# Transformer block with SSD and gated-delta mixers, adaptive normalisation and FFN

A Trainium2 kernel in Tile, and a series of changes to it. Each change is traced through the code, then its result is given.

The kernel splits weights and activations into high and low `F32R` parts, and `mm3` sums three products per tile in PSUM. Projections of the `hhi` and `hlo` tiles run through `proj`, most of them through `conv`, and through `silu`, and are spilled to DRAM tiles such as `xt_d`, `kT_d` and `gate_d`. Python generators emit the work in steps: `weave` interleaves projection steps with the SSD steps, and a loop over `hg` then runs `gdn_chain`, `gdn_prep`, projections, gates and `gdn_finish` for four head pairs. After that `out_part`, the normalisation and the FFN build the output. Tile derives the waits between conflicting reads and writes from the order in which the code reads and writes each tile, and a tag's slots limit how many of its tiles are open at once.

## The inputs

The reference program's inputs, by name, type and shape:

~~~text
x: float32 [1, 512, 1024]
c: float32 [1, 1024]
ctx: float32 [1, 256, 1024]
c_ctx: float32 [1024]
w_ada: float32 [1, 1024, 6144]
b_ada: float32 [1, 6144]
w_in: float32 [1, 1024, 6720]
conv_w_ssd: float32 [1, 5, 1536]
conv_b_ssd: float32 [1, 1536]
dt_bias_ssd: float32 [1, 2, 16]
a_log_ssd: float32 [1, 2, 16]
d_skip_ssd: float32 [1, 16]
norm_w_ssd: float32 [1, 1024]
conv_w_gdn: float32 [1, 5, 3072]
dt_bias_gdn: float32 [1, 2, 8]
a_log_gdn: float32 [1, 2, 8]
norm_w_gdn: float32 [1, 128]
w_out: float32 [1, 2048, 1024]
ln1_g: float32 [1, 1024]
ln1_b: float32 [1, 1024]
w_ffn_gate: float32 [1, 1024, 2816]
w_ffn_up: float32 [1, 1024, 2816]
w_ffn_down: float32 [1, 2816, 1024]
ln2_g: float32 [1, 1024]
ln2_b: float32 [1, 1024]
~~~

## The kernel

This version passes the check below. Parts that the changes do not touch are left out, as marked.

~~~python
import math
from contextlib import ExitStack
from itertools import chain
import concourse.bass as bass
import concourse.tile as tile
from concourse import mybir
from concourse._compat import with_exitstack
F32 = mybir.dt.float32
F32R = mybir.dt.float32r
AF = mybir.ActivationFunctionType
ALU = mybir.AluOpType
AX = mybir.AxisListType
D = 1024
SEQ = 512
CTX = 256
TOK = SEQ + CTX
KD = D // 128
DFF = 2816
KF = DFF // 128
BIG = 3.0e38
ALPHA = 2.0 ** 0.25
LN_EPS = 1e-5
RMS_EPS = 1e-6
Z0, XBC0, DT0, QKV0, GATE0, B0, A0 = 0, 1024, 2560, 2592, 5664, 6688, 6704
P_, Q_ = 0, 1
LAT_PAIRS = [(j, 7 - j) for j in range(4)]
CTX_PAIRS = [(0, 3), (1, 2)]
STEPS = [(P_, 4), (P_, 5), (Q_, 5), (Q_, 4), (P_, 0), (P_, 1), (P_, 2), (P_, 3), (Q_, 3), (Q_, 2), (Q_, 1), (Q_, 0)]
# ... lines 29 to 34 left out
):
    nc = tc.nc
    V, S, G, T = nc.vector, nc.scalar, nc.gpsimd, nc.tensor
    if dump is None:
        def dump(name, ap):
            pass
    const = ctx.enter_context(tc.tile_pool(name="const", bufs=1))
    wp = ctx.enter_context(tc.tile_pool(name="wp", bufs=2))
    dram = ctx.enter_context(tc.tile_pool(name="dram", bufs=1, space=bass.MemoryType.DRAM))
    mmps = ctx.enter_context(ExitStack())
    psm = mmps.enter_context(tc.tile_pool(name="psm", bufs=3, space=bass.MemoryType.PSUM))
    psa = mmps.enter_context(tc.tile_pool(name="psa", bufs=1, space=bass.MemoryType.PSUM))
    pst_ = mmps.enter_context(tc.tile_pool(name="pst_", bufs=1, space=bass.MemoryType.PSUM))
    psc = mmps.enter_context(tc.tile_pool(name="psc", bufs=1, space=bass.MemoryType.PSUM))
    def pa(shape, name):
        return psa.tile(shape, F32, tag="pa", name=name)
    def ptp(shape, name):
        return pst_.tile(shape, F32, tag="tp", name=name)
    def pch(shape, name, tag):
        return psc.tile(shape, F32, tag=tag, name=name)
    ident = const.tile([128, 128], F32, name="ident")
# ... lines 56 to 58 left out
    def tri(name, val_keep, fill, n, upper, pool=const):
        t = pool.tile([128, n], F32, name=name)
        G.memset(t, val_keep)
        G.affine_select(out=t, in_=t, compare_op=ALU.is_ge, fill=fill, base=0,
                        pattern=[[1 if upper else -1, n]], channel_multiplier=-1 if upper else 1)
        return t
    grd_f = tri("grd_f", 0.0, -BIG, 128, True)
    grd_b = tri("grd_b", 0.0, -BIG, 128, False)
    ones = const.tile([128, 128], F32, name="ones")
    grd64 = const.tile([128, 2, 64], F32, name="grd64")
    grdA = const.tile([128, 64], F32, name="grdA")
# ... lines 70 to 76 left out
    below = const.tile([128, 128], mybir.dt.uint8, name="below")
    V.tensor_scalar(out=below, in0=grd_f, scalar1=0.0, scalar2=None, op0=ALU.is_lt)
    mhalf = const.tile([128, 64], F32, name="mhalf")
# ... lines 80 to 82 left out
    hpool = hstack.enter_context(tc.tile_pool(name="hp", bufs=1, side="right"))
    hhi = hpool.tile([128, KD, TOK], F32R, name="hhi")
    hlo = hpool.tile([128, KD, TOK], F32R, name="hlo")
    mod = const.tile([128, 16, 2], F32, name="mod")
    vecs = const.tile([128, 272], F32, name="vecs")
# ... lines 88 to 94 left out
    with tc.tile_pool(name="setup", bufs=1) as sp:
        c16 = sp.tile([16, 128], F32, name="c16")
# ... lines 97 to 99 left out
        for k in range(KD):
            w = sp.tile([128, 2048], F32, tag="wa", bufs=6, name="wa")
            nc.sync.dma_start(out=w, in_=w_ada[0, k * 128:(k + 1) * 128, 0:2048])
            wa.append(w)
        xin = sp.tile([128, 6, D], F32, name="xin")
# ... lines 105 to 107 left out
        rows = sp.tile([128, 3, 128], F32, name="rows")
# ... lines 109 to 122 left out
        xT = sp.tile([128, KD, TOK], F32, name="xT")
        for k in range(KD):
            pt = psm.tile([128, 512], F32, tag="mm", name="pt")
            pt2 = psm.tile([128, 256], F32, tag="mm", name="pt2")
# ... lines 127 to 131 left out
        sil = sp.tile([128, 16], F32, name="sil")
        s16 = sp.tile([16, 128], F32, name="s16")
# ... lines 134 to 137 left out
        silc = const.tile([128, 8], F32, name="silc")
# ... lines 139 to 144 left out
        arow = sp.tile([128, 512], F32, name="arow")
# ... lines 146 to 156 left out
        for k in range(KD):
            h32 = sp.tile([128, TOK], F32, tag="h32", bufs=3, name="h32")
# ... lines 159 to 165 left out
    def load(src, kt=KD, n=128):
        w = wp.tile([128, kt, n], F32, tag="raw", bufs=3, name="raw")
        nc.sync.dma_start(out=w, in_=src)
        return w
    def split(raw, lo_eng):
        kt = raw.shape[1]
        n = raw.shape[2]
        hi = wp.tile([128, kt, n], F32R, tag="hi", bufs=2, name="hi")
        lo = wp.tile([128, kt, n], F32R, tag="lo", bufs=2, name="lo")
        S.copy(out=hi, in_=raw)
        lo_eng.tensor_tensor(out=lo, in0=raw, in1=hi.bitcast(F32), op=ALU.subtract)
        return hi, lo
    def mm3(ps, hi, lo, a_hi, a_lo, kt, first=True, last=True):
        for k in range(kt):
            T.matmul(ps, hi[:, k, :], a_hi[k], start=(first and k == 0), stop=False)
            T.matmul(ps, hi[:, k, :], a_lo[k], start=False, stop=False)
            T.matmul(ps, lo[:, k, :], a_hi[k], start=False, stop=(last and k == kt - 1))
    def win(c0, n):
        return w_in[0].rearrange("(k p) c -> p k c", p=128)[:, :, c0:c0 + n]
    h_lat = ([hhi[:, k, 0:SEQ] for k in range(KD)], [hlo[:, k, 0:SEQ] for k in range(KD)])
    h_ctx = ([hhi[:, k, SEQ:TOK] for k in range(KD)], [hlo[:, k, SEQ:TOK] for k in range(KD)])
    def proj(raw, with_ctx, lo_eng=G):
        hi, lo = split(raw, lo_eng)
        pl = psm.tile([128, SEQ], F32, tag="mm", name="pl")
        mm3(pl, hi, lo, *h_lat, KD)
        pcx = None
        if with_ctx:
            pcx = psm.tile([128, CTX], F32, tag="mm", name="pcx")
            mm3(pcx, hi, lo, *h_ctx, KD)
        return pl, pcx
    cv = hstack.enter_context(tc.tile_pool(name="cv", bufs=2, side="right"))
    ssd_stack = ctx.enter_context(ExitStack())
    sd = ssd_stack.enter_context(tc.tile_pool(name="sd", bufs=1))
    yT_d = dram.tile([16, 128, SEQ], F32, name="yT_d")
    def permuted(op, dst, src, with_ctx, dctx=None, sctx=None):
        d = dst[:, 0:SEQ].rearrange("p (c t) -> p c t", t=64)
        s = src[:, 0:SEQ].rearrange("p (c t) -> p c t", t=64)
        op(d[:, 0:8:2, :], s[:, 0:4, :])
        for cc in range(4, 8):
            op(d[:, 2 * (7 - cc) + 1, :], s[:, cc, :])
        if with_ctx:
            d = dst[:, SEQ:TOK].rearrange("p (c t) -> p c t", t=64)
            s = src[:, SEQ:TOK].rearrange("p (c t) -> p c t", t=64)
            op(d[:, 0:4:2, :], s[:, 0:2, :])
            op(d[:, 3, :], s[:, 2, :])
            op(d[:, 1, :], s[:, 3, :])
    def conv(pl, pcx, w5, bias):
        acc = cv.tile([128, TOK], F32, tag="acc", name="acc")
# ... lines 214 to 227 left out
    def silu(out, in_):
        S.activation(out=out, in_=in_, func=AF.Silu)
    def to_tok(srcT, nt, evac):
        for t0 in range(0, nt, 4):
            n = min(4, nt - t0)
            pt = ptp([128, n, 128], "ptok")
            for t in range(n):
                T.transpose(pt[:, t, :], srcT[:, (t0 + t) * 128:(t0 + t + 1) * 128], ident)
            evac(t0, n, pt)
    bT_d = dram.tile([2, 128, TOK], F32, name="bT_d")
    cT_d = dram.tile([2, 128, SEQ], F32, name="cT_d")
    bt_d = dram.tile([2, 128, 6, 128], F32, name="bt_d")
    xt_d = dram.tile([2, 128, 6, 512], F32, name="xt_d")
    zt_d = dram.tile([2, 128, 4, 512], F32, name="zt_d")
    def spill_tok(srcT, nt, dst_d):
        dst = cv.tile([128, 6, 128], F32, tag="dst", name="dst")
        to_tok(srcT, nt, lambda t0, n, p: S.copy(out=dst[:, t0:t0 + n, :], in_=p))
        nc.scalar.dma_start(out=dst_d, in_=dst[:, 0:nt, :])
    def ssd_proj(g):
        pl, pcx = proj(load(win(XBC0 + 1024 + 128 * g, 128)), True)
        m = 8 + g
        bT = cv.tile([128, TOK], F32, tag="chT", name="bT")
        silu(bT, conv(pl, pcx, cw_ssd[:, :, m], cb_ssd[:, m:m + 1]))
        nc.scalar.dma_start(out=bT_d[g], in_=bT)
        spill_tok(bT, 6, bt_d[g])
        yield
        pl, pcx = proj(load(win(XBC0 + 1280 + 128 * g, 128)), False)
        m = 10 + g
        cT = cv.tile([128, TOK], F32, tag="chT", name="cT")[:, 0:SEQ]
        silu(cT, conv(pl, None, cw_ssd[:, :, m], cb_ssd[:, m:m + 1])[:, 0:SEQ])
        nc.scalar.dma_start(out=cT_d[g], in_=cT)
        yield
        for i in range(4):
            m = 4 * g + i
            pl, pcx = proj(load(win(XBC0 + 128 * m, 128)), True)
            xsT = cv.tile([128, TOK], F32, tag="chT", name="xsT")
            silu(xsT, conv(pl, pcx, cw_ssd[:, :, m], cb_ssd[:, m:m + 1]))
            spill_tok(xsT, 6, xt_d[g, :, :, i * 128:(i + 1) * 128])
            yield
    def z_proj(g):
        for i in range(4):
            pl, _ = proj(load(win(Z0 + 512 * g + 128 * i, 128)), False)
            zT = cv.tile([128, TOK], F32, tag="chT", name="zT")[:, 0:SEQ]
            silu(zT, pl)
            spill_tok(zT, 4, zt_d[g, :, :, i * 128:(i + 1) * 128])
            yield
    def ssd_load(g, pool):
        r = {"xtok": pool.tile([128, 6, 512], F32, name="xtok"), "bT": pool.tile([128, TOK], F32, name="bT"),
             "cT": pool.tile([128, SEQ], F32, name="cT"), "btok": pool.tile([128, 6, 128], F32, name="btok")}
        for nm, src in (("btok", bt_d), ("xtok", xt_d), ("bT", bT_d), ("cT", cT_d)):
            nc.sync.dma_start(out=r[nm], in_=src[g])
        return r
    def b3(ap, n):
        return ap.unsqueeze(2).to_broadcast([ap.shape[0], ap.shape[1], n])
    def ssd_states(g, r):
        xtok, btok, bT, cT = r["xtok"], r["btok"], r["bT"], r["cT"]
        hs = slice(8 * g, 8 * g + 8)
        x4 = xtok.rearrange("p t (h c) -> p t h c", h=8)
        cbt = r["cbt"] = sd.tile([128, 4, 128], F32, tag="cbt", name="cbt")
        pcb = pa([128, 4, 128], "pcb")
        for t in range(4):
            T.matmul(pcb[:, t, :], bT[:, t * 128:(t + 1) * 128], cT[:, t * 128:(t + 1) * 128], start=True, stop=True)
        S.copy(out=cbt, in_=pcb)
        cbd = sd.tile([128, 4], F32, tag="cbd", name="cbd")
        cf = sd.tile([128, 4, 8], F32, tag="cf", name="cf")
        for t in range(4):
            jk = sd.tile([128, 128], F32, tag="jk", name="jk")
            V.tensor_tensor(out=jk, in0=cbt[:, t, :], in1=ident, op=ALU.mult)
            S.activation(out=jk, in_=jk, func=AF.Copy, accum_out=cbd[:, t:t + 1])
        V.tensor_tensor(out=cf, in0=dtc[:, 0:4, 16 + 8 * g:24 + 8 * g], in1=b3(cbd, 8), op=ALU.mult)
        V.tensor_tensor(out=cf, in0=cf, in1=bcv[:, 96 + 8 * g:104 + 8 * g].unsqueeze(1).to_broadcast([128, 4, 8]), op=ALU.add)
        yacc = r["yacc"] = sd.tile([128, 4, 512], F32, tag="yacc", name="yacc")
        for t in range(4):
            G.tensor_tensor(out=yacc[:, t, :].rearrange("p (h c) -> p h c", h=8), in0=x4[:, t], in1=b3(cf[:, t, :], 64), op=ALU.mult)
        cur = [None, None]
        orders = ([4, 5, 0, 1, 2, 3], [5, 4, 3, 2, 1, 0])
        for i in range(6):
            for d in range(2):
                t = orders[d][i]
                if t < 4:
                    po = pch([128, 512], "po", "c0")
                    T.matmul(po, cT[:, t * 128:(t + 1) * 128], cur[d], start=True, stop=True)
                    yo = sd.tile([128, 512], F32, tag="yo", bufs=2, name="yo")
                    V.tensor_tensor(out=yo.rearrange("p (h c) -> p h c", h=8), in0=po.rearrange("p (h c) -> p h c", h=8),
                                    in1=b3(eacs[:, d, t, hs], 64), op=ALU.mult)
                    G.tensor_tensor(out=yacc[:, t, :], in0=yacc[:, t, :], in1=yo, op=ALU.add)
                if i == 5:
                    continue
                xw = sd.tile([128, 512], F32, tag="xw", bufs=2, name="xw")
                V.tensor_tensor(out=xw.rearrange("p (h c) -> p h c", h=8), in0=x4[:, t],
                                in1=b3(wdt[:, d, t, hs], 64), op=ALU.mult)
                pst = pch([128, 512], "pst", "c1")
                T.matmul(pst, btok[:, t, :], xw, start=True, stop=True)
                new = sd.tile([128, 512], F32, tag=f"st{d}", bufs=2, name="state")
                if cur[d] is None:
                    S.copy(out=new, in_=pst)
                else:
                    V.tensor_tensor(out=new.rearrange("p (h c) -> p h c", h=8),
                                    in0=cur[d].rearrange("p (h c) -> p h c", h=8),
                                    in1=b3(decs[:, d, t, hs], 64), op=ALU.mult)
                    V.tensor_tensor(out=new, in0=new, in1=pst, op=ALU.add)
                cur[d] = new
            yield
    def ssd_intra(g, r):
        cbt, yacc = r["cbt"], r["yacc"]
        x4 = r["xtok"].rearrange("p t (h c) -> p t h c", h=8)
        hs = slice(8 * g, 8 * g + 8)
        msk = below.unsqueeze(1).to_broadcast([128, 8, 128])
        for t in range(4):
            rows_ = []
            for d in range(2):
                rb = sd.tile([128, 8, 128], F32, tag=f"rb{d}", bufs=2, name="rb")
                nc.sync.dma_start(out=rb.rearrange("p h l -> p (h l)"),
                                  in_=a_d[d, t, hs, :].rearrange("h l -> (h l)").unsqueeze(0).to_broadcast([128, 1024]))
                rows_.append(rb)
            rf, rb = rows_
            for j in range(8):
                S.activation(out=rf[:, j, :], in_=rf[:, j, :], func=AF.Identity, bias=nacs[:, t, 8 * g + j:8 * g + j + 1])
            G.tensor_tensor(out=rb, in0=rb, in1=b3(acs[:, 1, t, hs], 128), op=ALU.subtract)
            V.copy_predicated(rf, msk, rb)
            S.activation(out=rf, in_=rf, func=AF.Exp)
            V.tensor_tensor(out=rf, in0=rf, in1=cbt[:, t, :].unsqueeze(1).to_broadcast([128, 8, 128]), op=ALU.mult)
            G.tensor_tensor(out=rb, in0=rf, in1=b3(dtc[:, t, 16 + 8 * g:24 + 8 * g], 128), op=ALU.mult)
            for j in range(8):
                S.activation(out=rf[:, j, :], in_=rf[:, j, :], func=AF.Copy, scale=dtc[:, t, 8 * g + j:8 * g + j + 1])
            V.copy_predicated(rf, msk, rb)
            pd = pch([128, 512], "pd", "pD")
            for j in range(8):
                T.matmul(pd[:, j * 64:(j + 1) * 64], rf[:, j, :], x4[:, t, j, :], start=True, stop=True)
            V.tensor_tensor(out=yacc[:, t, :], in0=yacc[:, t, :], in1=pd, op=ALU.add)
            yield
    def ssd_finish(g, r):
        yacc = r["yacc"]
        zt = sd.tile([128, 4, 512], F32, tag="zt", name="zt")
        nc.sync.dma_start(out=zt, in_=zt_d[g])
        ss = sd.tile([128, 4], F32, tag="ss", name="ss")
        for t in range(4):
            G.tensor_tensor(out=yacc[:, t, :], in0=yacc[:, t, :], in1=zt[:, t, :], op=ALU.mult)
            S.activation(out=zt[:, t, :], in_=yacc[:, t, :], func=AF.Square, accum_out=ss[:, t:t + 1])
        V.tensor_scalar(out=ss, in0=ss, scalar1=1.0 / 512, scalar2=RMS_EPS, op0=ALU.mult, op1=ALU.add)
        G.tensor_tensor(out=ss, in0=ss, in1=mhalf[:, 0:4], op=ALU.pow)
        for t in range(4):
            V.tensor_scalar(out=yacc[:, t, :], in0=yacc[:, t, :], scalar1=ss[:, t:t + 1], scalar2=None, op0=ALU.mult)
        for i in range(4):
            py = pa([128, 4, 128], "py")
            for t in range(4):
                T.transpose(py[:, t, :], yacc[:, t, i * 128:(i + 1) * 128], ident)
            py = py.rearrange("p t c -> p (t c)")
            w = nw_ssd[:, 4 * g + i:4 * g + i + 1]
            yT = sd.tile([128, SEQ], F32, tag="yT", bufs=2, name="yT")
            S.activation(out=yT, in_=py, func=AF.Copy, scale=w)
            nc.scalar.dma_start(out=yT_d[4 * g + i], in_=yT)
    o_d = dram.tile([4, 128, 4, 2, 128], F32, name="o_d")
    ssq = const.tile([128, 8, 4], F32, name="ssq")
    ssk = const.tile([128, 8, 6], F32, name="ssk")
    def perm_silu(acc, dlat, dctx):
        a = acc[:, 0:SEQ].rearrange("p (c t) -> p c t", t=64)
        silu(dlat[:, :, 0, :], a[:, 0:4, :])
        for cc in range(4, 8):
            silu(dlat[:, 7 - cc, 1, :], a[:, cc, :])
        if dctx is not None:
            a = acc[:, SEQ:TOK].rearrange("p (c t) -> p c t", t=64)
            silu(dctx[:, :, 0, :], a[:, 0:2, :])
            silu(dctx[:, 1, 1, :], a[:, 2, :])
            silu(dctx[:, 0, 1, :], a[:, 3, :])
    def halves(t):
        return t.rearrange("p j (f t) -> p j f t", f=2)
    def pairs_to_tok(src, n, evac):
        pt = ptp([128, n, 128], "pkt")
        for j in range(n):
            T.transpose(pt[:, j, :], src[:, j, :], ident)
        evac(pt)
    kT_d = dram.tile([8, 128, 6, 128], F32, name="kT_d")
    qT_d = dram.tile([8, 128, 4, 128], F32, name="qT_d")
    kt_d = dram.tile([8, 128, 6, 128], F32, name="kt_d")
    vt_d = dram.tile([8, 128, 6, 128], F32, name="vt_d")
    gate_d = dram.tile([8, 128, 4, 128], F32, name="gate_d")
    def gdn_proj(hg):
        for i in range(2):
            h = 2 * hg + i
            for nm, m in (("k", 8 + h), ("v", 16 + h), ("q", h)):
                pl, pcx = proj(load(win(QKV0 + 128 * m, 128)), nm != "q")
                acc = conv(pl, pcx, cw_gdn[:, :, m], None)
                src = cv.tile([128, 6, 128], F32, tag="chT", name="src")
                perm_silu(acc, halves(src[:, 0:4, :]), None if nm == "q" else halves(src[:, 4:6, :]))
                if nm == "q":
                    nc.scalar.dma_start(out=qT_d[h], in_=src[:, 0:4, :])
                    def ev(pt):
                        for j in range(4):
                            jk = cv.tile([128, 128], F32, tag="junk", bufs=1, name="jk")
                            S.activation(out=jk, in_=pt[:, j, :], func=AF.Square, accum_out=ssq[:, h, j:j + 1])
                    pairs_to_tok(src, 4, ev)
                else:
                    dst = cv.tile([128, 6, 128], F32, tag="dst", name="dst")
                    pairs_to_tok(src[:, 0:4, :], 4, lambda pt: S.copy(out=dst[:, 0:4, :], in_=pt))
                    pairs_to_tok(src[:, 4:6, :], 2, lambda pt: S.copy(out=dst[:, 4:6, :], in_=pt))
                    if nm == "k":
                        nc.scalar.dma_start(out=kT_d[h], in_=src)
                        for j in range(6):
                            jk = cv.tile([128, 128], F32, tag="junk", bufs=1, name="jk")
                            S.activation(out=jk, in_=dst[:, j, :], func=AF.Square, accum_out=ssk[:, h, j:j + 1])
                    nc.scalar.dma_start(out=(kt_d if nm == "k" else vt_d)[h], in_=dst)
                yield
    def gdn_load(hg):
        r = {"k": gp.tile([128, 2, 6, 128], F32, tag="kl", bufs=2, name="kl"),
             "q": gp.tile([128, 2, 4, 128], F32, tag="ql", bufs=2, name="ql")}
        nc.sync.dma_start(out=r["k"], in_=kT_d[2 * hg:2 * hg + 2].rearrange("h p j t -> p h j t"))
        nc.sync.dma_start(out=r["q"], in_=qT_d[2 * hg:2 * hg + 2].rearrange("h p j t -> p h j t"))
        return r
    def gdn_prep(hg, r):
# ... lines 438 to 440 left out
        r2 = gd.tile([128, 2, 6], F32, tag="r2", bufs=2, name="r2")
# ... lines 442 to 445 left out
        c1 = gd.tile([128, 2, 2, 6], F32, tag="c1", bufs=2, name="c1")
        ee = gd.tile([128, 2, 2, 6], F32, tag="ee", bufs=2, name="ee")
        cn = gd.tile([128, 2, 2, 6], F32, tag="cn", bufs=2, name="cn")
# ... lines 449 to 458 left out
        er = gd.tile([24, 128], F32, tag="er", name="er")
        S.copy(out=er, in_=pe)
        e_d = dram.tile([2, 24, 64], F32, tag="e_d", bufs=2, name="e_d")
        for hf in range(2):
            nc.scalar.dma_start(out=e_d[hf], in_=er[:, 64 * hf:64 * hf + 64])
        at = gd.tile([128, 32, 64], F32, tag="at", name="at")
# ... lines 465 to 471 left out
        qk = gd.tile([128, 2, 2, 4, 64], F32, tag="qk", bufs=2, name="qk")
# ... lines 473 to 484 left out
        eb = gd.tile([128, 12, 64], F32, tag="s1", name="eb")
# ... lines 486 to 515 left out
        us = gd.tile([128, 32, 32], F32, tag="s1", name="us")
# ... lines 517 to 520 left out
        rr = gd.tile([128, 32, 32], F32, tag="s2", name="rr")
        G.memset(rr, 0.0)
        G.memset(rr.rearrange("p a b -> p (a b)")[:, 0:1024:33], 1.0)
        for c in range(31, 0, -1):
            tm = gd.tile([128, 32, 32], F32, tag="s3", name="tm")
# ... lines 526 to 531 left out
        rx = gd.tile([128, 32, 32], F32, tag="s1", name="rx")
        ry = gd.tile([128, 32, 32], F32, tag="s3", name="ry")
# ... lines 534 to 536 left out
        tt = gd.tile([128, 24, 64], F32, tag="tt", bufs=2, name="tt")
        G.memset(tt, 0.0)
        t4 = tt.rearrange("p (h y j) t -> p h y j t", h=2, y=2)
        def n4(t, ty):
            return t.rearrange("p (h y j) t -> p h y j t", h=2, y=2)[:, :, ty]
# ... lines 542 to 547 left out
        yt = gd.tile([128, 24, 32], F32, tag="s2", name="yt")
# ... lines 549 to 578 left out
    def gdn_chain(hg, r):
        n0 = 24 * hg
        hs = slice(2 * hg, 2 * hg + 2)
        oacc = r["o"] = gd.tile([128, 4, 2, 128], F32, tag="oacc", name="oacc")
# ... lines 583 to 586 left out
        for si, (ty, j) in enumerate(STEPS):
# ... lines 588 to 590 left out
            vs = gd.tile([128, 2, 128], F32, tag="vs", bufs=3, name="vs")
# ... lines 592 to 596 left out
            if lat:
                qg = gd.tile([128, 2, 128], F32, tag="qg", bufs=2, name="qg")
                nc.sync.dma_start(out=qg, in_=eg_d[n0 + 6 * ty + j:n0 + 13 + 6 * ty + j:12, :].unsqueeze(0).to_broadcast([128, 2, 128]))
                G.tensor_tensor(out=qg, in0=qg, in1=r["q"][:, :, j, :], op=ALU.mult)
                if ty == Q_:
                    oq = gd.tile([128, 2, 128], F32, tag="oq", name="oq")
            pc, rhs, u, uw = [None, None], [None, None], [None, None], [None, None]
            for i in range(2):
                pc[i] = psc.tile([128, 3, 128], F32, tag=f"c{i}", name="pc")
# ... lines 606 to 610 left out
                rhs[i] = gd.tile([128, 128], F32, tag=f"rhs{i}", name="rhs")
                V.scalar_tensor_tensor(out=rhs[i], in0=pc[i][:, 0, :], scalar=r["cn"][:, i, ty, j:j + 1], in1=vs[:, i, :],
                                       op0=ALU.mult, op1=ALU.add)
            for i in range(2):
                for ps in (lo, up):
                    T.matmul(pc[i][ps, 1, :], r["tt"][ps, i, ty, j, :], rhs[i][ps, :], start=True, stop=True)
                if not last:
                    uw[i] = gd.tile([128, 128], F32, tag=f"uw{i}", name="uw")
                    S.activation(out=uw[i], in_=pc[i][:, 1, :], func=AF.Copy, scale=w4[:, i, ty, j:j + 1])
            for i in range(2):
                if not last:
                    if i == 0:
                        pDs = psc.tile([128, 2, 2, 128], F32, tag="pD", name="pD")
                    pD = pDs[:, i]
                    new = gd.tile([128, 2, 128], F32, tag=f"st{i}", bufs=2, name="st")
# ... lines 626 to 634 left out
                if lat:
                    u[i] = gd.tile([128, 128], F32, tag=f"u{i}", bufs=2, name="u")
# ... lines 637 to 646 left out
    def gate_proj(h):
        pl, _ = proj(load(win(GATE0 + 128 * h, 128)), False)
        gT = cv.tile([128, 4, 128], F32, tag="chT", name="gT")
        perm_silu(pl, halves(gT), None)
        pt = ptp([128, 4, 128], "pgt")
        for j in range(4):
            T.transpose(pt[:, j, :], gT[:, j, :], ident)
        gt = cv.tile([128, 4, 128], F32, tag="dst", name="gt")
        S.copy(out=gt, in_=pt)
        nc.scalar.dma_start(out=gate_d[h], in_=gt)
    def gdn_finish(hg, oacc, keep=None):
        f = gd.tile([128, 2, 4], F32, tag="f", name="f")
        jk = gd.tile([128, 128], F32, tag="fx", name="jk")
        for i in range(2):
            for j in range(4):
                S.activation(out=jk, in_=oacc[:, j, i, :], func=AF.Square, accum_out=f[:, i, j:j + 1])
        fs = gd.tile([128, 2, 4], F32, tag="fs", name="fs")
        hs = slice(2 * hg, 2 * hg + 2)
        V.tensor_scalar(out=fs, in0=ssq[:, hs, :], scalar1=RMS_EPS, scalar2=128.0 * RMS_EPS, op0=ALU.add, op1=ALU.mult)
        V.scalar_tensor_tensor(out=f, in0=f, scalar=1.0 / 128, in1=fs, op0=ALU.mult, op1=ALU.add)
        G.tensor_tensor(out=f, in0=f, in1=mhalf[:, 0:8].rearrange("p (a b) -> p a b", a=2), op=ALU.pow)
        for i in range(2):
            h = 2 * hg + i
            gt = gd.tile([128, 4, 128], F32, tag="fx", name="gt")
            nc.sync.dma_start(out=gt, in_=gate_d[h])
            pT = pch([128, 8, 64], "poT", "c0")
            for j in range(4):
                V.scalar_tensor_tensor(out=oacc[:, j, i, :], in0=oacc[:, j, i, :], scalar=f[:, i, j:j + 1], in1=gt[:, j, :],
                                       op0=ALU.mult, op1=ALU.mult)
                T.transpose(pT[:, j:8 - j:7 - 2 * j, :], oacc[:, j, i, :], ident)
            pT = pT.rearrange("p c t -> p (c t)")
            if keep is not None:
                S.activation(out=keep[:, i, 0], in_=pT, func=AF.Copy, scale=nw_gdn)
                V.scalar_tensor_tensor(out=keep[:, i, 1], in0=pT, scalar=nw_gdn, in1=keep[:, i, 0].bitcast(F32),
                                       op0=ALU.mult, op1=ALU.subtract)
                continue
            yT = gd.tile([128, SEQ], F32, tag="fx", name="oT")
            S.activation(out=yT, in_=pT, func=AF.Copy, scale=nw_gdn)
            nc.scalar.dma_start(out=yT_d[8 + h], in_=yT)
            dump(f"yT{8 + h}", yT)
    def run(*gens):
        for g_ in gens:
            for _ in g_:
                pass
    def weave(*parts):
        live = [[0.5 / n, n, g_] for g_, n in parts]
        while live:
            e = min(live, key=lambda x_: x_[0])
            try:
                next(e[2])
                e[0] += 1.0 / e[1]
            except StopIteration:
                live.remove(e)
    run(ssd_proj(0))
    smstack = ctx.enter_context(ExitStack())
    sm = smstack.enter_context(tc.tile_pool(name="sm", bufs=1))
    cum_f = tri("cum_f", 1.0, 0.0, 128, True, sm)
    cum_b = tri("cum_b", 1.0, 0.0, 128, False, sm)
    cumP = sm.tile([128, 128], F32, name="cumP")
    cumQ = sm.tile([128, 128], F32, name="cumQ")
    one_l = sm.tile([128, 128], F32, name="one_l")
    one_u = sm.tile([128, 128], F32, name="one_u")
# ... lines 709 to 716 left out
    raws = wp.tile([128, KD, 128], F32, tag="raw", bufs=3, name="raws")
# ... lines 718 to 721 left out
    R = cv.tile([128, TOK], F32, tag="chT", name="R")[0:64]
# ... lines 723 to 725 left out
    bcv = const.tile([128, 112], F32, name="bcv")
    def bcast_row(ap2d, n):
        return ap2d.rearrange("a b -> (a b)").unsqueeze(0).to_broadcast([128, n])
# ... lines 729 to 733 left out
    aex = const.tile([128, 48], F32, name="aex")
    S.activation(out=aex, in_=bcv[:, 48:96], func=AF.Exp)
    V.tensor_scalar(out=aex, in0=aex, scalar1=-1.0, scalar2=None, op0=ALU.mult)
    Rp = cv.tile([128, TOK], F32, tag="chT", name="Rp")[0:64]
# ... lines 738 to 743 left out
    NS = 48
    xs_ = sm.tile([128, 6, NS], F32, tag="xs_", name="xs_")
# ... lines 746 to 749 left out
    ez = cv.tile([128, TOK], F32, tag="acc", name="ez")
    e_, z_ = (ez[:, i * 6 * NS:(i + 1) * 6 * NS].rearrange("p (t n) -> p t n", t=6) for i in range(2))
    q_ = sm.tile([128, 6, NS], F32, tag="q_", name="q_")
    p_ = sm.tile([128, 6, NS], F32, tag="p_", name="p_")
# ... lines 754 to 765 left out
    spl = const.tile([128, 6, NS], F32, name="spl")
# ... lines 767 to 769 left out
    gl = sm.tile([128, 6, 2, 16], F32, tag="gl", name="gl")
# ... lines 771 to 775 left out
    lb = const.tile([128, 2, 8, 2, 6], F32, name="lb")
# ... lines 777 to 782 left out
    def hslice(ap, ty):
        return ap.rearrange("p (h y j) -> p h y j", h=8, y=2)[:, :, ty, :]
# ... lines 785 to 788 left out
    gcol = const.tile([128, 96], F32, name="gcol")
    decl = const.tile([128, 2, 96], F32, name="decl")
    wend = const.tile([128, 96], F32, name="wend")
    egc = const.tile([128, 96], F32, name="egc")
# ... lines 793 to 800 left out
    sgn = sm.tile([128, 8, 2, 6], F32, name="sgn")
# ... lines 802 to 804 left out
    gsc = const.tile([128, 96], F32, name="gsc")
# ... lines 806 to 809 left out
    grow = cv.tile([128, TOK], F32, tag="chT", name="grow")[0:96, 0:384].rearrange("p (a t) -> p a t", a=3)
    V.tensor_copy(out=grow[:, 0:2, :], in_=pgr)
    S.activation(out=grow[:, 2, :], in_=pgr[:, 0, :], func=AF.Exp)
    g_d = dram.tile([2, 2, 96, 64], F32, name="g_d")
    eg_d = dram.tile([96, 128], F32, name="eg_d")
# ... lines 815 to 818 left out
    las = sm.tile([128, 2, 6, 16], F32, tag="las", name="las")
    V.tensor_tensor(out=las.rearrange("p d t h -> p t d h"), in0=dtc.rearrange("p t (d h) -> p t d h", d=2),
                    in1=aex[:, 0:32].rearrange("p (d h) -> p d h", d=2).unsqueeze(1).to_broadcast([128, 6, 2, 16]),
                    op=ALU.mult)
    pacs = pa([128, 2, 192], "pacs")
    T.matmul(pacs[:, 0, 0:96], cum_f, las[:, 0].rearrange("p t h -> p (t h)"), start=True, stop=True)
    T.matmul(pacs[:, 0, 96:192], cum_b, las[:, 1].rearrange("p t h -> p (t h)"), start=True, stop=True)
    T.matmul(pacs[:, 1, :], ones, las.rearrange("p d t h -> p (d t h)"), start=True, stop=True)
    acs = const.tile([128, 2, 6, 16], F32, name="acs")
    eacs = const.tile([128, 2, 6, 16], F32, name="eacs")
    decs = const.tile([128, 2, 6, 16], F32, name="decs")
    wdt = const.tile([128, 2, 6, 16], F32, name="wdt")
    f2 = "p d t h -> p (d t h)"
    V.tensor_copy(out=acs.rearrange(f2), in_=pacs[:, 0, :])
    nacs = const.tile([128, 6, 16], F32, name="nacs")
    V.tensor_scalar(out=nacs, in0=acs[:, 0], scalar1=-1.0, scalar2=None, op0=ALU.mult)
    S.activation(out=eacs.rearrange(f2), in_=pacs[:, 0, :], func=AF.Exp)
    S.activation(out=decs.rearrange(f2), in_=pacs[:, 1, :], func=AF.Exp)
    V.tensor_tensor(out=wdt.rearrange(f2), in0=pacs[:, 1, :], in1=acs.rearrange(f2), op=ALU.subtract)
    V.tensor_scalar(out=wdt, in0=wdt, scalar1=0.0, scalar2=None, op0=ALU.min)
    S.activation(out=wdt.rearrange(f2), in_=wdt.rearrange(f2), func=AF.Exp)
    V.tensor_tensor(out=wdt.rearrange("p d t h -> p t d h"), in0=wdt.rearrange("p d t h -> p t d h"),
                    in1=dtc.rearrange("p t (d h) -> p t d h", d=2), op=ALU.mult)
    dump("acs", acs)
    a_d = dram.tile([2, 4, 16, 128], F32, name="a_d")
    for d in range(2):
        par = pa([64, 128], "par")
        T.transpose(par, acs[:, d, 0:4, :].rearrange("p t h -> p (t h)"), ident)
        arw = sm.tile([64, 128], F32, tag="arw", bufs=2, name="arw")
        V.tensor_copy(out=arw, in_=par)
        nc.sync.dma_start(out=a_d[d].rearrange("t h l -> (t h) l"), in_=arw)
    smstack.close()
    def gates(a, b):
        for h in range(a, b):
            gate_proj(h)
            yield
    S0 = ssd_load(0, sd)
    weave((chain(ssd_proj(1), z_proj(0)), 10), (chain(ssd_states(0, S0), ssd_intra(0, S0)), 10))
    ssd_finish(0, S0)
    S1 = ssd_load(1, sd)
    weave((chain(z_proj(1), gdn_proj(0)), 10), (chain(ssd_states(1, S1), ssd_intra(1, S1)), 10))
    ssd_finish(1, S1)
    ssd_stack.close()
    if stop <= 2:
        return
    gd = mixer.enter_context(tc.tile_pool(name="gd", bufs=1))
    gp = mixer.enter_context(tc.tile_pool(name="gp", bufs=1))
    kdz = [gd.tile([128, 2, 2, 128], F32, name=f"kdz{i}") for i in range(3)]
    for t_ in kdz:
        G.memset(t_, 0.0)
    R = [gdn_load(0)]
    run(gdn_prep(0, R[0]))
    run(gdn_proj(1))
    fills = [gdn_proj(2), gdn_proj(3)]
    ohl = None
    for hg in range(4):
        run(gdn_chain(hg, R[hg]))
        if hg < 3:
            R.append(gdn_load(hg + 1))
            run(gdn_prep(hg + 1, R[hg + 1]))
        if hg < 2:
            run(fills[hg])
            run(gates(4 * hg, 4 * hg + 4))
        if hg == 1:
            hstack.close()
            post = ctx.enter_context(tc.tile_pool(name="post", bufs=1, side="right"))
            x1 = post.tile([128, 4, D], F32, name="x1")
            mod2 = post.tile([128, 2, 8], F32, name="mod2")
            f1 = ctx.enter_context(ExitStack())
            fp = f1.enter_context(tc.tile_pool(name="fp", bufs=1, side="right"))
            ohl = fp.tile([128, 2, 2, SEQ], F32R, name="ohl")
        gdn_finish(hg, R[hg]["o"], ohl if hg == 3 else None)
    def bc_row(pool, nm, src):
        t = pool.tile([128, D], F32, tag=nm, name=nm)
        nc.sync.dma_start(out=t, in_=src.to_broadcast([128, D]))
        return t
    def pch1(shape, name):
        return pch(shape, name, "c1")
    def ada_segment(pool, seg, row, pst):
        acc = pool.tile([128, D], F32, tag="aacc", name="aacc")
        for k in range(KD):
            w = pool.tile([128, D], F32, tag="wa2", bufs=2, name="wa2")
            nc.sync.dma_start(out=w, in_=w_ada[0, k * 128:(k + 1) * 128, seg * D:(seg + 1) * D])
            if k == 0:
                V.tensor_scalar(out=acc, in0=w, scalar1=silc[:, 0:1], scalar2=None, op0=ALU.mult)
            else:
                V.scalar_tensor_tensor(out=acc, in0=w, scalar=silc[:, k:k + 1], in1=acc, op0=ALU.mult, op1=ALU.add)
        if isinstance(row, int):
            pb = pst([128, 8], "pb8")
            for m in range(8):
                T.matmul(pb[:, m:m + 1], acc[:, m * 128:(m + 1) * 128], ones[:, 0:1], start=True, stop=True)
            V.tensor_tensor(out=mod2[:, row], in0=pb, in1=bada[:, 8 * seg:8 * seg + 8], op=ALU.add)
        else:
            for n in range(2):
                pb = pst([128, 512], "pb")
                T.matmul(pb, ones, acc[:, n * 512:(n + 1) * 512], start=True, stop=True)
                V.tensor_tensor(out=row[:, n * 512:(n + 1) * 512], in0=row[:, n * 512:(n + 1) * 512], in1=pb, op=ALU.add)
    def slab(w2d, k0, n0, gate, pool, nb):
        raw = wp.tile([128, 2, 512], F32, tag="raw", bufs=3, name="raw")
        nc.sync.dma_start(out=raw, in_=w2d[k0 * 128:(k0 + 2) * 128, n0:n0 + 512].rearrange("(k p) c -> p k c", p=128))
        hi = pool.tile([128, 2, 512], F32R, tag="hi", bufs=nb, name="whi")
        lo = pool.tile([128, 2, 512], F32R, tag="lo", bufs=nb, name="wlo")
        if gate is not None:
            V.tensor_tensor(out=raw, in0=raw, in1=gate[:, n0:n0 + 512].unsqueeze(1).to_broadcast([128, 2, 512]), op=ALU.mult)
        split_to(raw, hi, lo, G)
        return hi, lo
    def split_to(raw, hi, lo, eng):
        S.copy(out=hi, in_=raw)
        eng.tensor_tensor(out=lo, in0=raw, in1=hi.bitcast(F32), op=ALU.subtract)
    def load_act(pool, kk):
        raw = wp.tile([128, SEQ], F32, tag="raw", bufs=3, name="yraw")
        nc.sync.dma_start(out=raw, in_=yT_d[kk])
        hi = pool.tile([128, SEQ], F32R, tag="yhi", bufs=2, name="yhi")
        lo = pool.tile([128, SEQ], F32R, tag="ylo", bufs=2, name="ylo")
        split_to(raw, hi, lo, G)
        return hi, lo
    def mmt(ps, ahi, alo, whi, wlo, first, last):
        T.matmul(ps, ahi, whi, start=first, stop=False)
        T.matmul(ps, ahi, wlo, start=False, stop=False)
        T.matmul(ps, alo, whi, start=False, stop=last)
    def tok(t):
        return slice(t * 128, (t + 1) * 128)
    def add_x1(ps, t, n):
        xs = x1[:, t, n * 512:(n + 1) * 512]
        V.tensor_tensor(out=xs, in0=xs, in1=ps, op=ALU.add)
    def out_part(k0, k1, first):
        for n in range(2):
            pss = [psm.tile([128, 512], F32, tag="mm", name="pw") for _ in range(3)] + [ptp([128, 512], "pw")]
            for kk in range(k0, k1, 2):
                whi, wlo = slab(w_out[0], kk, n * 512, None, wp, 2)
                for q in range(2):
                    yhi, ylo = load_act(fp, kk + q)
                    for t in range(4):
                        mmt(pss[t], yhi[:, tok(t)], ylo[:, tok(t)], whi[:, q], wlo[:, q], kk + q == k0, kk + q == k1 - 1)
            for t in range(4):
                if first:
                    S.copy(out=x1[:, t, n * 512:(n + 1) * 512], in_=pss[t])
                else:
                    add_x1(pss[t], t, n)
    def stats(t, n, st):
        V.bn_stats(out=st[:, n, :], in_=x1[:, t, n * 512:(n + 1) * 512])
    def rstd(st):
        mv = post.tile([128, 2], F32, tag="bmv", bufs=2, name="bmv")
        V.bn_aggr(out=mv, in_=st.rearrange("p a b -> p (a b)"))
        rs = post.tile([128, 1], F32, tag="brs", bufs=2, name="brs")
        V.tensor_scalar(out=rs, in0=mv[:, 1:2], scalar1=LN_EPS, scalar2=None, op0=ALU.add)
        G.tensor_tensor(out=rs, in0=rs, in1=mhalf[:, 0:1], op=ALU.pow)
        return mv[:, 0:1], rs
    def stat_tile():
        return post.tile([128, 2, 6], F32, tag="bst", bufs=4, name="bst")
    out_part(0, 8, True)
    g1 = bc_row(fp, "g1", b_ada[:, 2 * D:3 * D])
    ada_segment(fp, 2, g1, pch1)
    ada_segment(fp, 3, 1, pch1)
    ada_segment(fp, 4, 0, pch1)
    V.tensor_scalar(out=mod2[:, 0], in0=mod2[:, 0], scalar1=1.0, scalar2=None, op0=ALU.add)
    tmc = post.tile([128, 8], F32, name="tmc")
    V.tensor_tensor(out=tmc, in0=ln1c[:, 1], in1=mod2[:, 0], op=ALU.mult)
    V.tensor_tensor(out=mod2[:, 1], in0=mod2[:, 1], in1=tmc, op=ALU.add)
    V.tensor_tensor(out=mod2[:, 0], in0=mod2[:, 0], in1=ln1c[:, 0], op=ALU.mult)
    out_part(8, 12, False)
    for t in range(4):
        xr = fp.tile([128, D], F32, tag="aacc", name="xr")
        nc.sync.dma_start(out=xr, in_=x[0, t * 128:(t + 1) * 128, :])
        V.tensor_tensor(out=x1[:, t, :], in0=x1[:, t, :], in1=g1, op=ALU.mult)
        V.scalar_tensor_tensor(out=x1[:, t, :], in0=xr, scalar=ALPHA, in1=x1[:, t, :], op0=ALU.mult, op1=ALU.add)
    mixer.close()
    mmps.close()
    psm = ctx.enter_context(tc.tile_pool(name="psm2", bufs=5, space=bass.MemoryType.PSUM))
    psa = ctx.enter_context(tc.tile_pool(name="psa2", bufs=3, space=bass.MemoryType.PSUM))
    h2s = ctx.enter_context(ExitStack())
    h2p = h2s.enter_context(tc.tile_pool(name="h2p", bufs=1))
    h2hi = h2p.tile([128, KD, SEQ], F32R, name="h2hi")
    h2lo = h2p.tile([128, KD, SEQ], F32R, name="h2lo")
    f2s = ctx.enter_context(ExitStack())
    fq2 = f2s.enter_context(tc.tile_pool(name="fp2", bufs=1))
    om = []
    for kk in (12, 13):
        hi = fq2.tile([128, SEQ], F32R, tag=f"ohi{kk}", name="ohi")
        lo = fq2.tile([128, SEQ], F32R, tag=f"olo{kk}", name="olo")
        raw = wp.tile([128, SEQ], F32, tag="raw", bufs=3, name="yraw")
# ... lines 1000 to 1003 left out
    pss = [psm.tile([128, 512], F32, tag="mm", name="pw") for _ in range(4)]
# ... lines 1005 to 1014 left out
    for t in range(4):
        pw = psm.tile([128, 512], F32, tag="mm", name="pw")
# ... lines 1017 to 1022 left out
        nb = post.tile([128, 1], F32, tag="nb", bufs=2, name="nb")
        V.scalar_tensor_tensor(out=nb, in0=mu, scalar=-1.0, in1=rs, op0=ALU.mult, op1=ALU.mult)
        S.activation(out=x1[:, t, :], in_=x1[:, t, :], func=AF.Identity, scale=rs, bias=nb)
        for k4 in range(2):
            ph = psa.tile([128, 4, 128], F32, tag="pa", name="ph")
            hb = fq2.tile([128, 4, 128], F32, tag="hb", bufs=2, name="hb")
# ... lines 1029 to 1040 left out
    def paf(shape, name):
        return psa.tile(shape, F32, tag="pa", name=name)
    dn = ctx.enter_context(tc.tile_pool(name="dn", bufs=1, side="right"))
    fq = ctx.enter_context(tc.tile_pool(name="fq", bufs=1, side="right"))
    guhi = fq.tile([128, KF, SEQ], F32R, name="guhi")
    gulo = fq.tile([128, KF, SEQ], F32R, name="gulo")
    def ffn_slab(wsrc, m):
        return split(load(wsrc[0].rearrange("(k p) c -> p k c", p=128)[:, :, m * 128:(m + 1) * 128]), G)
    def ffn_mm(ps, hl, a, b):
        mm3(ps[:, a:b], *hl, [h2hi[:, k, a:b] for k in range(KD)], [h2lo[:, k, a:b] for k in range(KD)], KD)
    for m in range(KF):
        pgu = [psm.tile([128, SEQ], F32, tag="mm", name="pf") for _ in range(2)]
# ... lines 1053 to 1056 left out
        sg = fq.tile([128, SEQ], F32, tag="sg", bufs=2, name="sg")
# ... lines 1058 to 1061 left out
        if m == 2:
            g2 = bc_row(dn, "g2", b_ada[:, 5 * D:6 * D])
            lnr = [bc_row(dn, "ln0", ln1_g), bc_row(dn, "ln1", ln1_b)]
            with tc.tile_pool(name="ad5", bufs=1, side="right") as ad5:
# ... lines 1066 to 1073 left out
    RES = 8
    rp = ctx.enter_context(tc.tile_pool(name="rp", bufs=1))
    st = [stat_tile() for _ in range(4)]
    for n in range(2):
        pss = [psm.tile([128, 512], F32, tag="mm", name="pd2") for _ in range(4)]
# ... lines 1079 to 1100 left out
_INS = ['x', 'c', 'ctx', 'c_ctx', 'w_ada', 'b_ada', 'w_in', 'conv_w_ssd', 'conv_b_ssd', 'dt_bias_ssd', 'a_log_ssd',
        'd_skip_ssd', 'norm_w_ssd', 'conv_w_gdn', 'dt_bias_gdn', 'a_log_gdn', 'norm_w_gdn', 'w_out', 'ln1_g', 'ln1_b',
        'w_ffn_gate', 'w_ffn_up', 'w_ffn_down', 'ln2_g', 'ln2_b']
_OUTS = [((1, 512, 1024), 'float32')]
def kernel(**inputs):
# ... lines 1106 to 1112 left out
    for name in _INS:
        a = _np.ascontiguousarray(inputs[name])
        arrays[f"in_{name}_dram"] = a
        args.append(nc.dram_tensor(f"in_{name}_dram", a.shape, _mybir.dt.from_np(a.dtype), kind="ExternalInput").ap())
    for i, (shape, dtype) in enumerate(_OUTS):
        dt = _mybir.dt.from_np(_np.dtype(dtype))
        args.append(nc.dram_tensor(f"out_{i}_dram", shape, dt, kind="ExternalOutput").ap())
# ... lines 1120 to 1124 left out
~~~

## The check

Each version is built for the chip and then run in the instruction-level simulator with its race detector on. The run must end, and the outputs must be finite and agree with the reference within bounds. A version can fail by a data race (a PSUM bank conflict among them), a semaphore race, a deadlock, NaN or inf, wrong values, a read of memory that it has not written, or a refusal by the build. The simulator fills memory that was never written with NaN and refuses most reads of bytes that still belong to an earlier tile. Tile gives a tile its slot at its first write; tiles of one tag take their slots in the order in which the code first writes them, while other ready work may be reordered; a deadlock over slots is found when the kernel is built.

## Change 1, to the kernel above

~~~diff
--- before.py
+++ after.py
@@ -341,8 +341,7 @@
                                   in_=a_d[d, t, hs, :].rearrange("h l -> (h l)").unsqueeze(0).to_broadcast([128, 1024]))
                 rows_.append(rb)
             rf, rb = rows_
-            for j in range(8):
-                S.activation(out=rf[:, j, :], in_=rf[:, j, :], func=AF.Identity, bias=nacs[:, t, 8 * g + j:8 * g + j + 1])
+            V.tensor_tensor(out=rf, in0=rf, in1=b3(acs[:, 0, t, hs], 128), op=ALU.subtract)
             G.tensor_tensor(out=rb, in0=rb, in1=b3(acs[:, 1, t, hs], 128), op=ALU.subtract)
             V.copy_predicated(rf, msk, rb)
             S.activation(out=rf, in_=rf, func=AF.Exp)
~~~

The change replaces the eight `S.activation` calls that add `nacs` to `rf` with one `V.tensor_tensor` that subtracts a broadcast of `acs[:, 0, t, hs]`. Two things are to be checked: whether the broadcast subtracts from each head's row of `rf` the value whose negative `nacs` supplied, and whether the in-place write of `rf` is ordered after its DMA load and before `V.copy_predicated`.

`nacs` is made by `V.tensor_scalar(out=nacs, in0=acs[:, 0], scalar1=-1.0, ...)`, so `nacs[:, t, 8 * g + j]` is the negative of `acs[:, 0, t, 8 * g + j]`. `hs` is `slice(8 * g, 8 * g + 8)`, so `acs[:, 0, t, hs]` is `[128, 8]` with column `j` the same head. `b3(..., 128)` unsqueezes a last dim and broadcasts it, giving `[128, 8, 128]`, the shape of `rf`. Row `rf[:, j, :]` therefore loses exactly the value whose negative the bias added, and in fp32 adding a negative equals subtracting.

`rf` is the `rb0` tile that `nc.sync.dma_start` fills from `a_d[0, t, hs, :]`. The new instruction reads and writes all of it, so Tile makes it wait for the DMA. `V.copy_predicated(rf, msk, rb)` comes after it in the code and overwrites part of the same tile, so it follows the subtraction, and `AF.Exp` follows that. Input and output share one access pattern, each element being read for its own write. Both SBUF inputs start at partition 0, one quadrant. The exponent's argument is unchanged.

Verdict: it passes the check.

Result: the version passed the check.

## Change 2, to the kernel above

This one passes the check and is taken as given; a later change starts from it.

~~~diff
--- before.py
+++ after.py
@@ -684,6 +684,29 @@
             S.activation(out=yT, in_=pT, func=AF.Copy, scale=nw_gdn)
             nc.scalar.dma_start(out=yT_d[8 + h], in_=yT)
             dump(f"yT{8 + h}", yT)
+    def bc_row(pool, nm, src):
+        t = pool.tile([128, D], F32, tag=nm, name=nm)
+        nc.sync.dma_start(out=t, in_=src.to_broadcast([128, D]))
+        return t
+    def ada_segment(pool, seg, row, pst):
+        acc = pool.tile([128, D], F32, tag="aacc", name="aacc")
+        for k in range(KD):
+            w = pool.tile([128, D], F32, tag="wa2", bufs=2, name="wa2")
+            nc.sync.dma_start(out=w, in_=w_ada[0, k * 128:(k + 1) * 128, seg * D:(seg + 1) * D])
+            if k == 0:
+                V.tensor_scalar(out=acc, in0=w, scalar1=silc[:, 0:1], scalar2=None, op0=ALU.mult)
+            else:
+                V.scalar_tensor_tensor(out=acc, in0=w, scalar=silc[:, k:k + 1], in1=acc, op0=ALU.mult, op1=ALU.add)
+        if isinstance(row, int):
+            pb = pst([128, 8], "pb8")
+            for m in range(8):
+                T.matmul(pb[:, m:m + 1], acc[:, m * 128:(m + 1) * 128], ones[:, 0:1], start=True, stop=True)
+            V.tensor_tensor(out=mod2[:, row], in0=pb, in1=bada[:, 8 * seg:8 * seg + 8], op=ALU.add)
+        else:
+            for n in range(2):
+                pb = pst([128, 512], "pb")
+                T.matmul(pb, ones, acc[:, n * 512:(n + 1) * 512], start=True, stop=True)
+                V.tensor_tensor(out=row[:, n * 512:(n + 1) * 512], in0=row[:, n * 512:(n + 1) * 512], in1=pb, op=ALU.add)
     def run(*gens):
         for g_ in gens:
             for _ in g_:
~~~

## Change 3, on top of change 2

~~~diff
--- before.py
+++ after.py
@@ -279,7 +279,7 @@
         return r
     def b3(ap, n):
         return ap.unsqueeze(2).to_broadcast([ap.shape[0], ap.shape[1], n])
-    def ssd_states(g, r):
+    def ssd_start(g, r):
         xtok, btok, bT, cT = r["xtok"], r["btok"], r["bT"], r["cT"]
         hs = slice(8 * g, 8 * g + 8)
         x4 = xtok.rearrange("p t (h c) -> p t h c", h=8)
@@ -299,6 +299,10 @@
         yacc = r["yacc"] = sd.tile([128, 4, 512], F32, tag="yacc", name="yacc")
         for t in range(4):
             G.tensor_tensor(out=yacc[:, t, :].rearrange("p (h c) -> p h c", h=8), in0=x4[:, t], in1=b3(cf[:, t, :], 64), op=ALU.mult)
+    def ssd_states(g, r):
+        xtok, btok, bT, cT, yacc = r["xtok"], r["btok"], r["bT"], r["cT"], r["yacc"]
+        hs = slice(8 * g, 8 * g + 8)
+        x4 = xtok.rearrange("p t (h c) -> p t h c", h=8)
         cur = [None, None]
         orders = ([4, 5, 0, 1, 2, 3], [5, 4, 3, 2, 1, 0])
         for i in range(6):
@@ -341,8 +345,7 @@
                                   in_=a_d[d, t, hs, :].rearrange("h l -> (h l)").unsqueeze(0).to_broadcast([128, 1024]))
                 rows_.append(rb)
             rf, rb = rows_
-            for j in range(8):
-                S.activation(out=rf[:, j, :], in_=rf[:, j, :], func=AF.Identity, bias=nacs[:, t, 8 * g + j:8 * g + j + 1])
+            V.tensor_tensor(out=rf, in0=rf, in1=b3(acs[:, 0, t, hs], 128), op=ALU.subtract)
             G.tensor_tensor(out=rb, in0=rb, in1=b3(acs[:, 1, t, hs], 128), op=ALU.subtract)
             V.copy_predicated(rf, msk, rb)
             S.activation(out=rf, in_=rf, func=AF.Exp)
@@ -853,8 +856,6 @@
     wdt = const.tile([128, 2, 6, 16], F32, name="wdt")
     f2 = "p d t h -> p (d t h)"
     V.tensor_copy(out=acs.rearrange(f2), in_=pacs[:, 0, :])
-    nacs = const.tile([128, 6, 16], F32, name="nacs")
-    V.tensor_scalar(out=nacs, in0=acs[:, 0], scalar1=-1.0, scalar2=None, op0=ALU.mult)
     S.activation(out=eacs.rearrange(f2), in_=pacs[:, 0, :], func=AF.Exp)
     S.activation(out=decs.rearrange(f2), in_=pacs[:, 1, :], func=AF.Exp)
     V.tensor_tensor(out=wdt.rearrange(f2), in0=pacs[:, 1, :], in1=acs.rearrange(f2), op=ALU.subtract)
@@ -876,10 +877,12 @@
             gate_proj(h)
             yield
     S0 = ssd_load(0, sd)
-    weave((chain(ssd_proj(1), z_proj(0)), 10), (chain(ssd_states(0, S0), ssd_intra(0, S0)), 10))
+    ssd_start(0, S0)
+    weave((chain(ssd_proj(1), z_proj(0)), 10), (ssd_states(0, S0), 6), (ssd_intra(0, S0), 4))
     ssd_finish(0, S0)
     S1 = ssd_load(1, sd)
-    weave((chain(z_proj(1), gdn_proj(0)), 10), (chain(ssd_states(1, S1), ssd_intra(1, S1)), 10))
+    ssd_start(1, S1)
+    weave((chain(z_proj(1), gdn_proj(0)), 10), (ssd_states(1, S1), 6), (ssd_intra(1, S1), 4))
     ssd_finish(1, S1)
     ssd_stack.close()
     if stop <= 2:
@@ -902,6 +905,16 @@
         if hg < 2:
             run(fills[hg])
             run(gates(4 * hg, 4 * hg + 4))
+        if hg == 2:
+            g1 = bc_row(fp, "g1", b_ada[:, 2 * D:3 * D])
+            ada_segment(fp, 2, g1, pa)
+            ada_segment(fp, 3, 1, pa)
+            ada_segment(fp, 4, 0, pa)
+            V.tensor_scalar(out=mod2[:, 0], in0=mod2[:, 0], scalar1=1.0, scalar2=None, op0=ALU.add)
+            tmc = post.tile([128, 8], F32, name="tmc")
+            V.tensor_tensor(out=tmc, in0=ln1c[:, 1], in1=mod2[:, 0], op=ALU.mult)
+            V.tensor_tensor(out=mod2[:, 1], in0=mod2[:, 1], in1=tmc, op=ALU.add)
+            V.tensor_tensor(out=mod2[:, 0], in0=mod2[:, 0], in1=ln1c[:, 0], op=ALU.mult)
         if hg == 1:
             hstack.close()
             post = ctx.enter_context(tc.tile_pool(name="post", bufs=1, side="right"))
@@ -990,15 +1003,6 @@
     def stat_tile():
         return post.tile([128, 2, 6], F32, tag="bst", bufs=4, name="bst")
     out_part(0, 8, True)
-    g1 = bc_row(fp, "g1", b_ada[:, 2 * D:3 * D])
-    ada_segment(fp, 2, g1, pch1)
-    ada_segment(fp, 3, 1, pch1)
-    ada_segment(fp, 4, 0, pch1)
-    V.tensor_scalar(out=mod2[:, 0], in0=mod2[:, 0], scalar1=1.0, scalar2=None, op0=ALU.add)
-    tmc = post.tile([128, 8], F32, name="tmc")
-    V.tensor_tensor(out=tmc, in0=ln1c[:, 1], in1=mod2[:, 0], op=ALU.mult)
-    V.tensor_tensor(out=mod2[:, 1], in0=mod2[:, 1], in1=tmc, op=ALU.add)
-    V.tensor_tensor(out=mod2[:, 0], in0=mod2[:, 0], in1=ln1c[:, 0], op=ALU.mult)
     out_part(8, 12, False)
     for t in range(4):
         xr = fp.tile([128, D], F32, tag="aacc", name="xr")
~~~

The change splits `ssd_start` from `ssd_states`, weaves `ssd_states` and `ssd_intra` separately, subtracts `acs` directly instead of adding `nacs`, and moves the `g1` and `mod2` work to `hg == 2` using `pa`. Two things are to be checked: whether `yacc` is initialised before, and keeps, every add from both generators, and whether `fp`, `post` and the single `pa` slot are available to `ada_segment` there.

`ssd_start` has no `yield`, so its call before `weave` emits `cbt`, `yacc` and the four `G.tensor_tensor` products that first fill `yacc[:, t, :]`. Both generators fetch `yacc` from `r` afterwards. `ssd_states` adds `yo` eight times on `G` and `ssd_intra` adds `pd` four times on `V`. Each is a read and write of `yacc[:, t, :]`, which Tile orders as the code emits them, so only the order of an fp32 sum differs. `po`, `pst` and `pd` keep separate tags `c0`, `c1`, `pD`. `weave` returns when `live` is empty, so `ssd_finish` sees all adds. Subtracting `acs[:, 0, t, hs]` equals adding `nacs`.

`post`, `mod2` and `fp` are made in iteration 1; the new block runs in iteration 2 with the definitions ahead of `run`. `psa` stays open until `mmps.close()`. The four `pb` tiles pass through its slot singly, each read by the `V.tensor_tensor` that follows its matmuls. Apart from the left-out lines of `gdn_chain`, the code that runs from the new place to the old one is printed, and none of it writes `silc`, `bada` or `ln1c`. `mixer.close()` follows both places, so the same pools are open.

Verdict: it passes the check.

Result: the version passed the check.

## Change 4, to the kernel above

~~~diff
--- before.py
+++ after.py
@@ -878,8 +878,8 @@
             run(gdn_prep(hg + 1, R[hg + 1]))
         if hg < 2:
             run(fills[hg])
-            run(gates(4 * hg, 4 * hg + 4))
         if hg == 1:
+            run(gates(0, 8))
             hstack.close()
             post = ctx.enter_context(tc.tile_pool(name="post", bufs=1, side="right"))
             x1 = post.tile([128, 4, D], F32, name="x1")
~~~

The change drops the per-iteration `gates(4 * hg, 4 * hg + 4)` runs and instead runs `gates(0, 8)` once at `hg == 1`, before `hstack.close()`. Two things are to be checked: whether all eight `gate_proj` calls finish with `hhi`, `hlo` and `cv` before those pools close, and whether each `gate_d[h]` is written before the `gdn_finish` call that loads it.

`gate_proj(h)` calls `proj(load(win(GATE0 + 128 * h, 128)), False)`, which reads `hhi` and `hlo` through `h_lat`, and it takes `gT` and `gt` from `cv`. `run(gates(0, 8))` drains the generator, so all eight calls are emitted before `hstack.close()`. The pools are open for all of them, and the first place holds.

The only printed writer of `gate_d[h]` is `nc.scalar.dma_start(out=gate_d[h], in_=gt)` in `gate_proj`. In iteration `hg == 0` the code runs `gdn_chain(0)`, `gdn_load(1)`, `gdn_prep(1)` and `fills[0]`; the `hg == 1` block is skipped. Then `gdn_finish(0, R[0]["o"], None)` runs with `h` 0 and 1 and issues `nc.sync.dma_start(out=gt, in_=gate_d[h])`. No `gate_proj` has been emitted by then.

Tile takes its dependencies from code order, so the write in iteration 1 is held behind this read, never the read behind the write. Each load brings in 128 × 4 × 128 elements that nothing wrote, NaN in the simulator. `gdn_finish(1)` and later calls find their heads written, but heads 0 and 1 multiply `oacc` by unwritten data.

Verdict: it produces NaN or inf.

Result: the version produced NaN or inf.

~~~text
NonfiniteError: gate_d_350 has 65536 nan elements, 100%
~~~
